# A change to a kernel

A Trainium2 kernel in raw Bass. Each change is traced through the code before it is run; then its result is given, and at the end why.

## The inputs

From the reference program:

~~~python
D_MODEL = 1024
BATCH = 1
SEQ = 512
DEPTH = 2
CHUNK = 64
Q_BLOCK = 128
EPS = 1e-6
NEG_INF = -1e30
MLA_HEADS = 8
QK_NOPE = 64
QK_ROPE = 32
V_HEAD = 64
Q_LORA = 256
KV_LORA = 128
ROPE_THETA = 10000.0
MLA_WIDTH = MLA_HEADS * V_HEAD
POOL_WINDOWS = (2, 4, 8, 16)
POOL_GROUPS = 4
POOL_GROUP_DIM = 64
POOL_WIDTH = POOL_GROUPS * POOL_GROUP_DIM
POOL_MAX_WIN = 16
SGU_BLOCK = 128
SGU_GROUPS = 4
SGU_GROUP_DIM = 64
SGU_WIDTH = SGU_GROUPS * SGU_GROUP_DIM
CONV_K = 3
CONV_WIDTH = 256
N_BRANCH = 4
D_FF = ((8 * D_MODEL + 3 * 256 - 1) // (3 * 256)) * 256
IN_SIZES = (Q_LORA, KV_LORA, QK_ROPE, POOL_WIDTH, SGU_WIDTH, SGU_WIDTH,
            CONV_WIDTH, CONV_WIDTH, CONV_WIDTH, N_BRANCH * D_MODEL)
IN_WIDTH = sum(IN_SIZES)
N_A = DEPTH // 2
N_B = DEPTH - N_A
LEFT_CHUNKS = 8
BAND = (LEFT_CHUNKS + 1) * CHUNK
PAD = LEFT_CHUNKS * CHUNK
D_RNN = D_MODEL
LRU_BLOCKS = 8
LRU_BW = D_RNN // LRU_BLOCKS
CONV_W = 4
LRU_C = 8.0
N_HEADS = 16
HEAD_DIM = D_MODEL // N_HEADS
def setup_inputs(seed=0):
    out = dict(first_inputs(seed))
    for name, value in second_inputs(seed + 1).items():
        if name != "x":
            out[name + "_2"] = value
    return out
def setup_inputs(seed=0):
    import zlib
    import numpy as np
    out = dict(_drawn_inputs(seed))
    spreads = {}
    factors = {'g_cq': 6.738,
     'g_ckv': 4.102,
     'a_norm_2': 4.298,
     'a_conv_b_2': 3.94,
     'a_b_gate_2': 8.0,
     'kv_norm_2': 8.0,
     'k_norm_2': 8.0,
     'b_norm_2': 8.0,
     'b_q_norm_2': 8.0,
     'b_rel_bias_2': 8.0}
    for name, (base, spread) in spreads.items():
        noise = np.random.default_rng([zlib.crc32(name.encode()), seed]).standard_normal(out[name].shape)
        drawn = base * np.exp(spread * noise) if base else spread * noise
        out[name] = __import__('jax').numpy.asarray(drawn.astype(out[name].dtype))
    for name, factor in factors.items():
        out[name] = (out[name] * factor).astype(out[name].dtype)
    return out
~~~

## The kernel

This version passes the check below. Parts that the changes do not touch are left out, as marked.

~~~python
import concourse.bass as bass
from concourse import mybir
from contextlib import ExitStack
F32 = mybir.dt.float32
F32R = mybir.dt.float32r
ALU = mybir.AluOpType
ACT = mybir.ActivationFunctionType
AX = mybir.AxisListType
P = 128
S = 512
D = 1024
DT = D // P
# ... lines 13 to 19 left out
HS = S // 2
S1_, S2_, S4_, S3_ = range(4)
COPY_G, COPY_R1, COPY_V, COPY_R2 = range(4)
BANK_Q, BANK_G, BANK_V, BANK_R = 4, 5, 6, 7
WSLOTS = 4
# ... lines 25 to 37 left out
QUARTERS = 4
STAGES = 2 * QUARTERS
PAIRS = 2 * (STAGES - 1)
# ... lines 41 to 67 left out
SPLIT, SRC, _at, _src = {}, {}, 0, 0
# ... lines 69 to 73 left out
    SPLIT[_n], SRC[_n] = _at, _src
# ... lines 75 to 77 left out
def build(nc, xT, w_all, vecs, cossin, win_fix, pool_w, sgu_wT, sgu_b, sgu_g, bias2, outT):
# ... lines 79 to 87 left out
    KB = 1024
    X = at("X", [P, DT, S], F32, room(16 * KB))
# ... lines 90 to 109 left out
    Y_hi = at("Y_hi", [P, 10, S], F32R, oy)
    Y_lo = at("Y_lo", [P, 10, S], F32R, oy + 20 * KB)
# ... lines 112 to 137 left out
    T_hi = at("T_hi", [P, 4, 4, HS], F32R, o1)
    T_raw = at("T_raw", [P, 4, 4, HS], F32, o1 + 16 * KB)
# ... lines 140 to 148 left out
    RS = at("RS", [P, S], F32, room(2 * KB))
# ... lines 150 to 170 left out
    with ctx:
        ps = ctx.enter_context(nc.psum_tensor("ps", [P, 8, S], F32))
# ... lines 173 to 175 left out
        w_hi_ready, w_lo_ready, w_used, unit_out = sem("w_hi_ready"), sem("w_lo_ready"), sem("w_used"), sem("unit_out")
        w_lo_half = sem("w_lo_half")
# ... lines 178 to 181 left out
        x_done = sem("x_done")
# ... lines 183 to 188 left out
        lo_ready = sem("lo_ready")
# ... lines 190 to 210 left out
        t_raw, t_sum, t_hi, t_lo_v, t_lo_g = sem("t_raw"), sem("t_sum"), sem("t_hi"), sem("t_lo_v"), sem("t_lo_g")
        st_sum, st_hi, st_lo = sem("st_sum"), sem("st_hi"), sem("st_lo")
        st_mm, st_copy, st_c, st_lin = sem("st_mm"), sem("st_copy"), sem("st_c"), sem("st_lin")
        d_mm, d_out = sem("d_mm"), sem("d_out")
# ... lines 215 to 276 left out
        def pair_at(n, i, w):
            return i * 4 + (PAIRS * n + w)
        def pair_unit(U0, i, w, j=0):
            return i * 16 + (U0 + 4 + 4 * w + j)
        def loads(u, c):
            return w_loaded[c % WSLOTS], (u - (c % WSLOTS)) * (16 // WSLOTS) + 16
        def sums_of(t, w, o, n=1):
            if w % 2 == 0:
                return t[0][:, o:o + n, :]
            return t[1 + o // 2][:, o % 2:o % 2 + n, :]
        def up_tile(w, j):
            return 4 * ((1 + w // 2) % 2) + 2 * (w % 2) + j
# ... lines 289 to 295 stand in the diff
            eng.dma_start(V[:], vecs).then_inc(consts_loaded, 16)
            eng.dma_start(w_raw[:, 0, :], w_all[0]).then_inc(w_loaded[0], 16)
            for k in range(DT):
                eng.dma_start(X[:, k, :], xT[k * P:(k + 1) * P, :]).then_inc(x_loaded[k], 16)
            for s in range(1, WSLOTS):
                eng.dma_start(w_raw[:, s, :], w_all[s]).then_inc(w_loaded[s], 16)
            eng.dma_start(CS[:], cossin).then_inc(tables_loaded, 16)
            eng.dma_start(winfix[:], win_fix).then_inc(tables_loaded, 16)
            with eng.Fori(1, NU // WSLOTS) as i:
                for s in range(WSLOTS):
                    eng.wait_ge(w_used, i * WSLOTS + (s - WSLOTS + 1))
                    eng.dma_start(w_raw[:, s, :], w_all[bass.ds(i * WSLOTS + s, 1)].rearrange("o p n -> (o p) n")).then_inc(w_loaded[s], 16)
            for k in range(DT):
                eng.wait_ge(x_done, XDONE["mlp1"] + k + 1)
                eng.dma_start(outT[k * P:(k + 1) * P, :], X[:, k, :]).then_inc(stored, 16)
            eng.wait_ge(stored, 16 * DT)
        @block.gpsimd
        def _(eng):
# ... lines 314 to 331 left out
            def low(u, s):
                eng.wait_ge(w_hi_ready, u + 1)
                nc.gpsimd.tensor_tensor(w_lo[:, s, 0:UNIT // 2], w_raw[:, s, 0:UNIT // 2], f(w_hi[:, s, 0:UNIT // 2]),
                                        ALU.subtract).then_inc(w_lo_half, 1)
                nc.gpsimd.tensor_tensor(w_lo[:, s, UNIT // 2:UNIT], w_raw[:, s, UNIT // 2:UNIT], f(w_hi[:, s, UNIT // 2:UNIT]),
                                        ALU.subtract).then_inc(w_lo_ready, 1)
            def lows(a, b):
                first, last = -(-a // WSLOTS), b // WSLOTS
# ... lines 340 to 346 left out
            def pooled(name):
# ... lines 348 to 358 left out
                eng.sem_inc(sq_pooled, 1)
            def low_pair(n, U0, i, w):
# ... lines 361 to 364 left out
                nc.gpsimd.tensor_tensor(w_lo[:, s1, S:UNIT], w_raw[:, s1, S:UNIT], f(w_hi[:, s1, S:UNIT]), ALU.subtract).then_inc(w_lo_half, 1)
                eng.wait_ge(st_sum, q * 4 + 4)
                nc.gpsimd.tensor_tensor(w_lo[:, s2, S:UNIT], w_raw[:, s2, S:UNIT], f(w_hi[:, s2, S:UNIT]), ALU.subtract).then_inc(w_lo_half, 1)
                nc.gpsimd.tensor_tensor(w_lo[:, s1, 0:S], w_raw[:, s1, 0:S], f(w_hi[:, s1, 0:S]), ALU.subtract).then_inc(w_lo_ready, 1)
                for m, o in enumerate((S1_, S2_, S4_, S3_)):
                    if m < 3:
                        eng.wait_ge(st_hi, q * 3 + (m + 1))
                    nc.gpsimd.tensor_tensor(sums_of(E_lo, w, o), sums_of(E_raw, w, o), f(E_hi[:, w % 2, o:o + 1, :]),
                                            ALU.subtract).then_inc(st_lo if m else w_lo_ready, 1)
            def low_mlp(n, U0):
                def low_tokens(t):
                    eng.wait_ge(t_hi, 4 * n + t + 2)
                    nc.gpsimd.tensor_tensor(T_lo[:, t, :, :], T_raw[:, t, :, :], f(T_hi[:, t, :, :]), ALU.subtract).then_inc(t_lo_g, 1)
                def window(i, w):
                    low_pair(n, U0, i, w)
                    if isinstance(i, int) and i == 0 and w == 0:
                        low_tokens(2)
                    for j in (2, 3):
                        low(pair_unit(U0, i, w, j), (U0 + j) % WSLOTS)
# ... lines 384 to 411 left out
            for h in range(H2):
                if h + 2 < H2:
                    widened(h + 2)
                eng.wait_ge(hi_ready, SPLIT["att2"] + h + 1)
                nc.gpsimd.tensor_tensor(of_tiles(Y_lo, h // 2, h), scaled2(h), f(of_tiles(Y_hi, h // 2, h)), ALU.subtract).then_inc(lo_ready, 1)
# ... lines 417 to 421 left out
        def _(act):
            def split_weights(u, c):
                if isinstance(u, int) and u >= NU:
                    return
                act.wait_ge(w_loaded[c % WSLOTS], (u - (c % WSLOTS)) * (16 // WSLOTS) + 16)
                nc.scalar.activation(w_hi[:, c % WSLOTS, :], w_raw[:, c % WSLOTS, :], ACT.Copy).then_inc(w_hi_ready, 1)
            def tick(u, c=None):
                split_weights(u + AHEAD, (u if c is None else c) + AHEAD)
            def norm_tile(name, src, ready, k, split, dst):
# ... lines 431 to 435 left out
                if on_pe:
                    nc.scalar.activation(dst(k), src(k), ACT.Copy, scale=v(name, k)).then_inc(hi_ready, 1)
# ... lines 438 to 444 left out
                if split:
                    nc.scalar.activation(dst(k), src(k), ACT.Copy, scale=v(name, k)).then_inc(hi_ready, 1)
# ... lines 447 to 553 left out
            for l in range(L1):
# ... lines 555 to 629 left out
                def ffn(size, off, u0, i, ticked=0, last=False, amid=()):
                    for j in range(size):
# ... lines 632 to 641 left out
                        nc.scalar.activation(Y_hi[:, j, :], XS[:, j % 2, :], ACT.Copy).then_inc(hi_ready, 1)
# ... lines 643 to 656 left out
            def rec_hi(k):
                act.wait_ge(src_ready, SRC["rec"] + k + 1)
                nc.scalar.activation(Y_hi[:, k, :], rec[:, k, :], ACT.Copy).then_inc(hi_ready, 1)
# ... lines 660 to 691 left out
            def lru_hi(k):
                act.wait_ge(src_ready, SRC["lru"] + k + 1)
                nc.scalar.activation(Y_hi[:, k, :], spare(k), ACT.Copy).then_inc(hi_ready, 1)
# ... lines 695 to 749 left out
            def tokens_split(n, k):
                nc.scalar.activation(T_raw[:, 0:3:2, k, :], X[:, k, :].rearrange("p (h c) -> p h c", c=HS), ACT.Copy,
                                     scale=v(f"mlp{n}", k)).then_inc(t_raw, 1)
# ... lines 753 to 757 left out
            def mlp(n, U0):
# ... lines 759 to 761 left out
                def hi_second(i, w):
                    u, c = pair_unit(U0, i, w), U0
                    act.wait_ge(*loads(u, c))
                    nc.scalar.activation(w_hi[:, c % WSLOTS, S:UNIT], w_raw[:, c % WSLOTS, S:UNIT], ACT.Copy).then_inc(w_hi_ready, 1)
                def hi_unit(i, w, j):
                    split_weights(pair_unit(U0, i, w, j), U0 + j)
                def hi_sum(i, w, o, m=1):
                    act.wait_ge(st_sum, pair_at(n, i, w) * 4 + (o + m))
                    nc.scalar.activation(E_hi[:, w % 2, o:o + m, :], sums_of(E_raw, w, o, m), ACT.Copy).then_inc(st_hi, 1)
                def copied(i, w, which):
                    q, u = pair_at(n, i, w), pair_unit(U0, i, w)
                    if which == COPY_G:
                        if not isinstance(q, int) or q:
                            act.wait_ge(st_lin, q * 2)
# ... lines 776 to 780 left out
                    b = {COPY_G: BANK_G, COPY_V: BANK_V}.get(which, BANK_R)
                    nc.scalar.activation(cp[:, which, :], ps[:, b, 0:HS], ACT.Copy).then_inc(st_copy, 1)
                def squared(i, w, a):
                    act.wait_ge(st_lin, pair_at(n, i, w) * 2 + (a + 1))
                    nc.scalar.activation(XS[:, a, :], fb[:, a, :], ACT.Square).then_inc(src_ready, 1)
                    nc.scalar.activation(Y_hi[:, up_tile(w, 1 - a), :], fb[:, a, :], ACT.Square).then_inc(hi_ready, 1)
                def relu(j):
                    act.wait_ge(w_used, U0 + j + 1)
                    nc.scalar.activation(fa[:, j % 2, :], ps[:, (U0 + j) % 4, :], ACT.Relu).then_inc(f_act, 1)
                def up_hi(j):
                    act.wait_ge(src_ready, SRC[f"mlp{n}"] + j + 1)
                    nc.scalar.activation(Y_hi[:, j, :], XS[:, j % 2, :], ACT.Copy).then_inc(hi_ready, 1)
                def window(i, w, last=False):
                    hi_unit(i, w, 3)
                    copied(i, w, COPY_G)
                    copied(i, w, COPY_R1)
                    copied(i, w, COPY_V)
                    if last:
                        hi_unit(i, w, 4)
                        hi_unit(i, w, 5)
                    else:
                        hi_second(i, w + 1)
                        hi_unit(i, w, 5)
                        hi_sum(i, w + 1, S1_)
                        hi_sum(i, w + 1, S2_)
                    copied(i, w, COPY_R2)
# ... lines 807 to 830 stand in the diff
                    window(0, w)
                with act.Fori(1, QUARTERS - 1) as i:
                    for w in range(4):
# ... lines 834 to 845 stand in the diff
            tick(UK)
            norm_root("kv_norm", D, by_token=True)
            def head_raw(i, u, b, dst, scale):
                act.wait_ge(w_used, u + 1)
                if i >= 2:
                    act.wait_ge(hn_mm, i - 1)
                nc.scalar.activation(SQ[:, i % 2, :], ps[:, b, :], ACT.Square)
                nc.scalar.activation(dst, ps[:, b, :], ACT.Copy, scale=scale).then_inc(hn_sq, 1)
            def head_root(i):
                act.wait_ge(hn_mean, i + 1)
                nc.scalar.activation(hn[:, 1, :], hn[:, 0, :], ACT.Sqrt).then_inc(hn_root, 1)
            def head_row(i):
# ... lines 858 to 860 left out
                nc.scalar.activation(XS[:, 0, :].rearrange("p (n d) -> p n d", d=HD2), hn[:, 2, :, None].to_broadcast([P, 8, HD2]), ACT.Copy).then_inc(hn_row, 1)
# ... lines 862 to 871 left out
            for u in range(UVV + 1, UVV + 8):
                tick(u)
                if u >= UVV + 5:
                    for k in range(2 * (u - UVV - 5), 2 * (u - UVV - 5) + 2):
                        act.wait_ge(w_used, u)
                        nc.scalar.activation(H_hi[:, k, :], X[:, k, :], ACT.Copy, scale=v("b_norm", k)).then_inc(hi_ready, 1)
            act.wait_ge(w_used, UVV + 8)
            for k in (6, 7):
                nc.scalar.activation(H_hi[:, k, :], X[:, k, :], ACT.Copy, scale=v("b_norm", k)).then_inc(hi_ready, 1)
# ... lines 881 to 900 left out
        def _(pe):
            MM = nc.tensor.matmul
            def three(out, wh, wl, xh, xl, start, stop, resumed=False):
                MM(out, wh, xh, start=start, stop=False, skip_group_check=resumed)
                MM(out, wh, xl, start=False, stop=False, skip_group_check=resumed)
                return MM(out, wl, xh, start=False, stop=stop, skip_group_check=resumed)
            def unit(u, c, out, xh, xl, tiles, free, ready=None, squares=None, step=1, made=lo_ready, by_half=False):
                pe.wait_ge(w_lo_half if by_half else w_lo_ready, u + 1)
                if free is not None:
                    pe.wait_ge(unit_out, free)
                s = c % WSLOTS
                for k in range(tiles):
                    if squares:
                        squares(k)
                    if ready is not None:
                        pe.wait_ge(made, ready + (step * (k + 1)))
                    if by_half and k == tiles // 2:
                        pe.wait_ge(w_lo_ready, u + 1)
                    m = three(out, w_hi[:, s, k * P:(k + 1) * P], w_lo[:, s, k * P:(k + 1) * P], xh(k), xl(k), k == 0, k == tiles - 1)
                m.then_inc(w_used, 1)
# ... lines 921 to 930 left out
            def in_pairs(u0, xh, xl, made, ready):
                for u in (u0, u0 + 1):
                    pe.wait_ge(w_lo_ready, u + 1)
                    pe.wait_ge(unit_out, u - 3)
                for k in range(DT):
                    pe.wait_ge(made, ready + k + 1)
                    first = product(u0, k, xh, xl)
                    second = product(u0 + 1, k, xh, xl)
                    if k == DT - 1:
                        first.then_inc(w_used, 1)
                        second.then_inc(w_used, 1)
            def together(u0, n, xh, xl, ready, summed, wide=5):
                for k in range(wide):
                    pe.wait_ge(hi_ready, ready + k + 1)
                    for u in range(u0, u0 + n):
                        if k == 0:
                            pe.wait_ge(w_lo_ready, u + 1)
                            pe.wait_ge(unit_out, u - 3)
                        high_products(u, k, xh)
                    pe.wait_ge(lo_ready, ready + k + 1)
                    for u in range(u0, u0 + n):
                        low_product(u, k, xl)
                for u in (u0, u0 + 1):
                    for k in range(wide, DT - 1):
                        pe.wait_ge(lo_ready, ready + k + 1)
                        product(u, k, xh, xl)
                sum_seven(summed)
                pe.wait_ge(lo_ready, ready + DT)
# ... lines 959 to 965 left out
            def join_late(u0, n, xh, xl, ready, wide=5, late=1):
                last = u0 + n - 1
                pe.wait_ge(w_lo_ready, last)
                pe.wait_ge(unit_out, last - 4)
                for k in range(wide):
                    pe.wait_ge(lo_ready, ready + k + 1)
                    for u in range(u0, last):
                        product(u, k, xh, xl)
                    if k == late:
                        pe.wait_ge(w_lo_ready, last + 1)
                        pe.wait_ge(unit_out, last - 3)
# ... lines 977 to 980 left out
                for u in range(u0, u0 + n):
                    for k in range(wide, DT):
                        if u == u0:
                            pe.wait_ge(lo_ready, ready + k + 1)
# ... lines 985 to 987 left out
            Yh, Yl = (lambda k: Y_hi[:, k, :]), (lambda k: Y_lo[:, k, :])
# ... lines 989 to 1115 left out
            def slot(l, h):
# ... lines 1117 to 1135 left out
                pe.wait_ge(w_lo_ready, u + 1)
                if h == 0:
                    pe.wait_ge(lo_ready, SPLIT[f"conv{l}"] + 2)
# ... lines 1139 to 1147 left out
                if h % 2:
                    pe.wait_ge(pt_a, g + 1)
                    pe.wait_ge(pt_v, g + 1)
                    if h > 1:
                        pe.wait_ge(lo_ready, SPLIT[f"att{l}"] + h // 2)
                    values(h - 1)
                gate(0)
            def attended(l):
                for q in range(U_YA):
                    u = first_units(l)["ya"] + q
                    pe.wait_ge(w_lo_ready, u + 1)
                    for e in range(2):
                        o = YA0 + 2 * q + e
                        freed(l, o)
                        for k in range(4):
                            if q == 0 and e == 0:
                                pe.wait_ge(lo_ready, SPLIT[f"att{l}"] + k + 1)
# ... lines 1165 to 1171 left out
            for l in range(L1):
# ... lines 1173 to 1208 left out
                pe.wait_ge(lo_ready, SPLIT[f"pool{l}"] + 2)
# ... lines 1210 to 1212 left out
                pe.wait_ge(w_lo_ready, u + 1)
# ... lines 1214 to 1250 left out
            def gates(q):
                u = U_GATE[q // 2]
                pe.wait_ge(w_lo_ready, u + 1)
# ... lines 1254 to 1258 left out
                for n in (2 * q, 2 * q + 1):
                    pe.wait_ge(lo_ready, SPLIT["rec"] + n + 1)
                    for e in range(2):
                        c0 = (2 * (n % 4) + e) * P
                        m = three(ps[:, 4 + 2 * (n % 2) + e, :], w_hi[:, u % 4, c0:c0 + P], w_lo[:, u % 4, c0:c0 + P], Y_hi[:, n, :], Y_lo[:, n, :], True, True)
# ... lines 1264 to 1275 left out
            join_late(UAO, 3, Yh, Yl, SPLIT["lru"])
            gemm(UAO + 3, DT - 3, Yh, Yl)
            def half_product(bank, wh, wl, xh, xl, fresh=True):
                for k in range(4):
                    c = slice(k * P, (k + 1) * P)
                    m = three(ps[:, bank, 0:HS], wh[:, c], wl[:, c], xh(k), xl(k), fresh and k == 0, k == 3, not fresh)
                return m
            def tokens(t):
                return (lambda k: T_hi[:, t, k, :]), (lambda k: T_lo[:, t, k, :])
            def half_of_h(k0, h):
                r = slice(h * HS, (h + 1) * HS)
                return (lambda k: H_hi[:, k0 + k, r]), (lambda k: H_lo[:, k0 + k, r])
            def mlp(n, U0):
                def slot_part(c, a):
                    s = c % WSLOTS
# ... lines 1291 to 1360 stand in the diff
                if i:
                    pe.wait_ge(hn_mean, i)
                else:
                    pe.wait_ge(eps_ready, 1)
                for j in range(4):
                    m = MM(ps[:, 7, 2 * j:2 * j + 2], SQ[:, i % 2, j * P:(j + 1) * P], ones64[:, 0:P:HD2], start=True, stop=True)
                m.then_inc(hn_mm, 1)
            def head_turn(i):
                pe.wait_ge(hn_row, i + 1)
                if i:
# ... lines 1371 to 1382 left out
            unit(UK, UK, ps[:, UK % 4, :], Hh, Hl, 8, UK - 1, SPLIT["kv_norm"])
# ... lines 1384 to 1389 left out
            for t in range(1, 8):
                if t >= 4:
                    pe.wait_ge(hn_sq, t - 3)
                unit(UK + t, UK + t, ps[:, t % 4, :], Hh, Hl, 8, UK + t - 3 if t < 4 else None, squares=between(t))
            for half in range(2):
                for q in range(4):
                    u = UVV + 4 * half + q
                    pe.wait_ge(w_lo_ready, u + 1)
# ... lines 1398 to 1402 left out
                    for k in range(2):
                        wh, wl = w_hi[:, u % 4, k * S:(k + 1) * S], w_lo[:, u % 4, k * S:(k + 1) * S]
# ... lines 1405 to 1410 left out
                        for i in range(4):
                            t = slice(i * P, (i + 1) * P)
                            first, last = q == 0 and k == 0, q == 3 and k == 1
# ... lines 1414 to 1439 left out
        def _(dve):
            VE = nc.vector
            links = [0]
            def link(ins):
                links[0] += 1
                ins.then_inc(chain, 1)
                dve.wait_ge(chain, links[0])
            def out_of(u):
                dve.sem_inc(unit_out, 1)
# ... lines 1449 to 1457 left out
            def root(name, dst):
                n, b, pb, t, on_pe = NORMS[name]
                dve.wait_ge(std_ready, n + 1)
                return VE.reciprocal(dst, SQ[:, 0 if on_pe else (b + t) % 2, :])
            def lo_gain(split, k, src, gain, hi, lo):
                dve.wait_ge(hi_ready, SPLIT[split] + k + 1)
                VE.scalar_tensor_tensor(lo, src, gain, f(hi), ALU.mult, ALU.subtract).then_inc(lo_ready, 1)
                dve.wait_ge(lo_ready, SPLIT[split] + k + 1)
# ... lines 1466 to 1473 left out
            def post_norm(p, name, then, split):
# ... lines 1475 to 1481 left out
                for k in range(DT):
                    VE.tensor_tensor(X[:, k, :], X[:, k, :], ps[:, 4, :], ALU.add).then_inc(x_done, 1)
                    dve.wait_ge(x_done, XDONE[name] + k + 1)
# ... lines 1485 to 1488 left out
            def scaled_out(u, dst):
                dve.wait_ge(w_used, u + 1)
                VE.tensor_tensor(dst, ps[:, u % 4, :], RS[:], ALU.mult).then_inc(unit_out, 1)
# ... lines 1492 to 1496 left out
            def moved(h):
# ... lines 1498 to 1504 left out
                VE.scalar_tensor_tensor(kept_pair(h, 1), ps[:, 2:4, S - w[1]:S], 1.0, rel_bias[:, hs, 2 * P - w[1]:2 * P], ALU.mult, ALU.add).then_inc(s_free, 1)
# ... lines 1506 to 1519 left out
            def attention(heads):
                def scaled(h):
                    dve.wait_ge(pv_done, 2 * H1 + h + 1)
                    if h >= 2:
                        dve.wait_ge(lo_ready, SPLIT["att2"] + h - 1)
# ... lines 1525 to 1620 left out
            def attended(l):
                def low(m):
                    dve.wait_ge(merged_hi, l * DT + m + 1)
                    VE.tensor_tensor(M_lo[:, m, :], XS[:, m % 2, :], f(M_hi[:, m, :]), ALU.subtract).then_inc(merged_lo, 1)
                    dve.wait_ge(merged_lo, l * DT + m + 1)
# ... lines 1626 to 1644 left out
            for l in range(L1):
# ... lines 1646 to 1741 left out
                def ffn(size, u0, i, off, lk, last=False):
# ... lines 1743 to 1772 left out
                    if last:
                        dve.sem_inc(sq_added, 1)
# ... lines 1775 to 1789 left out
            def rec_out(k):
                dve.wait_ge(w_used, U_REC[k] + 1)
                VE.tensor_tensor(recp[:, k, 3:515], ps[:, (B2 + k) % 4, :], RS[:], ALU.mult).then_inc(unit_out, 1)
                dve.wait_ge(unit_out, U_REC[k] + 1)
                if k == 7:
                    dve.sem_inc(unit_out, 1)
            def conv(k):
# ... lines 1797 to 1799 left out
                VE.scalar_tensor_tensor(rec[:, k, :], recp[:, k, 0:S], v("a_conv", k), tapped(k), ALU.mult, ALU.add).then_inc(src_ready, 1)
# ... lines 1801 to 1803 left out
            def gelu_out(n):
                dve.wait_ge(w_used, U_GELU[n] + 1)
                VE.tensor_tensor(gelu_g[:, n, :], ps[:, n % 4, :], RS[:], ALU.mult).then_inc(gelu_in, 1)
                dve.wait_ge(gelu_in, n + 1)
                dve.sem_inc(unit_out, 1)
                if n == 1:
                    dve.sem_inc(unit_out, 1)
# ... lines 1811 to 1814 left out
            def spread(n):
                dve.wait_ge(lru_sq, n + 1)
                VE.scalar_tensor_tensor(lru_t[:, n, :], spare(n) if n >= 4 else lru_u[:, n, :], 1.0, lru_t[:, n, :], ALU.add, ALU.mult).then_inc(lru_sum, 1)
# ... lines 1818 to 1883 left out
            def add_to_x(u, k, name):
                dve.wait_ge(w_used, u + 1)
                VE.tensor_tensor(X[:, k, :], X[:, k, :], ps[:, u % 4, :], ALU.add).then_inc(x_done, 1)
                dve.wait_ge(x_done, XDONE[name] + k + 1)
                dve.sem_inc(unit_out, 1)
            def token_sums(n, k):
# ... lines 1890 to 1896 left out
                if k == 3:
                    i.then_inc(t_sum, 1)
# ... lines 1899 to 1904 left out
            def mlp(n, U0):
                def low_tokens(t, h):
                    dve.wait_ge(t_hi, 4 * n + h)
                    VE.tensor_tensor(T_lo[:, t, :, :], T_raw[:, t, :, :], f(T_hi[:, t, :, :]), ALU.subtract).then_inc(t_lo_v, 1)
                def up(j):
                    dve.wait_ge(f_act, L1 * FT + 4 * n + j + 1)
                    dve.sem_inc(unit_out, 1)
# ... lines 1912 to 1914 left out
                    dve.wait_ge(src_ready, SRC[f"mlp{n}"] + j + 1)
                    dve.wait_ge(hi_ready, k0)
                    VE.tensor_tensor(Y_lo[:, j, :], XS[:, j % 2, :], f(Y_hi[:, j, :]), ALU.subtract).then_inc(lo_ready, 1)
                    dve.wait_ge(lo_ready, k0)
                def weight_sum(i, w, o):
                    q, c = pair_at(n, i, w), U0
                    second, first = c % WSLOTS, (c + 1) % WSLOTS
                    a21, a22 = w_raw[:, second, None, 0:S], w_raw[:, second, None, S:UNIT]
                    a11, a12 = w_raw[:, first, None, 0:S], w_raw[:, first, None, S:UNIT]
                    s1, s2 = sums_of(E_raw, w, S1_), sums_of(E_raw, w, S2_)
                    if o == S1_:
                        if not isinstance(q, int) or q >= 2:
                            dve.wait_ge(st_mm, q * 4 - 4)
                        dve.wait_ge(*loads(pair_unit(U0, i, w), c))
                        x = VE.tensor_tensor(s1, a21, a22, ALU.add)
                    elif o == S2_:
                        dve.wait_ge(*loads(pair_unit(U0, i, w, 1), c + 1))
                        dve.wait_ge(st_sum, q * 4 + 1)
                        x = VE.tensor_tensor(s2, s1, a11, ALU.subtract)
                    elif o == S4_:
                        dve.wait_ge(st_sum, q * 4 + 2)
                        x = VE.tensor_tensor(sums_of(E_raw, w, S4_), a12, s2, ALU.subtract)
                    else:
                        x = VE.tensor_tensor(sums_of(E_raw, w, S3_), a11, a21, ALU.subtract)
                    x.then_inc(st_sum, 1)
                def c11(i, w):
                    dve.wait_ge(st_copy, pair_at(n, i, w) * 4 + 2)
                    VE.tensor_tensor(fa[:, 0, 0:HS], ps[:, BANK_Q, 0:HS], cp[:, COPY_R1, :], ALU.add).then_inc(st_c, 1)
                def c12(i, w):
                    q = pair_at(n, i, w)
                    dve.wait_ge(st_copy, q * 4 + 4)
                    dve.wait_ge(st_mm, q * 4 + 3)
                    VE.tensor_tensor(fa[:, 0, HS:S], ps[:, BANK_V, 0:HS], cp[:, COPY_R2, :], ALU.add).then_inc(st_c, 1)
                def c2(i, w):
                    dve.wait_ge(st_mm, pair_at(n, i, w) * 4 + 4)
                    VE.tensor_tensor(fa[:, 1, HS:S], ps[:, BANK_R, 0:HS], cp[:, COPY_V, :], ALU.add).then_inc(unit_out, 1)
                    VE.tensor_tensor(fa[:, 1, 0:HS], ps[:, BANK_R, 0:HS], cp[:, COPY_G, :], ALU.add).then_inc(unit_out, 1)
                def linear(i, w, a):
                    if a:
                        dve.wait_ge(unit_out, pair_unit(U0, i, w, 3))
                    else:
                        dve.wait_ge(st_c, pair_at(n, i, w) * 2 + 2)
                    VE.scalar_tensor_tensor(fb[:, a, :], fa[:, a, :], 0.0, RS[:], ALU.max, ALU.mult).then_inc(st_lin, 1)
                def low(i, w, a):
                    k = up_tile(w, 1 - a)
                    dve.wait_ge(hi_ready, i * 8 + (SPLIT[f"mlp{n}"] + 4 + 2 * w + a + 1))
                    VE.tensor_tensor(Y_lo[:, k, :], XS[:, a, :], f(Y_hi[:, k, :]), ALU.subtract).then_inc(lo_ready, 1)
                def down(i, w, d):
                    m = 4 * (w % 2) + d
                    if d % 2:
                        dve.wait_ge(w_used, pair_unit(U0, i, w, 2 + d // 2) + 1)
# ... lines 1966 to 2020 stand in the diff
            mlp(0, UM0)
            dve.wait_ge(std_ready, NORMS["kv_norm"][0] + 1)
            e2 = hn[:, 3, :].rearrange("p (j n) -> p j n", n=2)
            for q in range(2):
                i = VE.tensor_scalar(e2[:, :, q:q + 1], ps[:, 7, 0:4].rearrange("p (j n) -> p j n", n=1), EPS / D, EPS * EPS, ALU.mult, ALU.add)
                if q == 0:
                    link(i)
            i.then_inc(eps_ready, 1)
            dve.wait_ge(eps_ready, 1)
            link(VE.reciprocal(st[:, 0, 8:12], st[:, 1, 8:12]))
            def head_mean(i):
                dve.wait_ge(hn_mm, i + 1)
                VE.scalar_tensor_tensor(hn[:, 0, :], ps[:, 7, 0:8], 1.0 / HD2, hn[:, 3, :], ALU.mult, ALU.add).then_inc(hn_mean, 1)
# ... lines 2034 to 2040 left out
            def head_scaled(i, dst, gain):
# ... lines 2042 to 2044 left out
                dve.sem_inc(unit_out, 1)
# ... lines 2046 to 2065 left out
            def v_out(half):
                for q in range(3):
                    dve.sem_inc(unit_out, 1)
                for i_ in range(4):
                    link(VE.tensor_scalar(V2[:, i_, half * S:(half + 1) * S], ps[:, V_BANK[half][i_], :], st[:, 0, 8 + i_:9 + i_], None, ALU.mult))
                dve.sem_inc(unit_out, 1)
# ... lines 2072 to 2100 left out
def lay_out(inp):
# ... lines 2102 to 2104 left out
    def cols(c):
        return slice(c, c + P)
    K8 = range(DT)
    units = []
    def unit(parts):
        u = np.zeros((P, UNIT), np.float32)
        at = 0
        for b in parts:
            u[:, at:at + b.shape[1]] = b
            at += b.shape[1]
        units.append(u)
    def column(w, c, rows=K8):
        return [w[r * P:(r + 1) * P][:, c] for r in rows]
    kr = np.r_[320:384, 384:416, 400:416, 384:400]
    for l in range(L1):
# ... lines 2120 to 2131 left out
        for m in range(DT):
# ... lines 2133 to 2135 left out
            unit([x for n in ("w_br_b", "w_br_c", "w_br_d") for x in column(inp[n][l], c, range(2))])
            if m + 1 < H1:
                head(m + 1)
            unit(column(w, cols(1952 + m * P)))
        for q in range(U_YA):
            unit([x for m in (2 * q, 2 * q + 1) for x in column(inp["w_br_a"][l], cols(m * P), range(4))])
        for m in range(DT):
            unit(column(inp["w_out"][l], cols(m * P)))
        t = 0
        for size in CHUNKS:
            for j in range(t, t + size):
                unit(column(inp["w_ffn_gate"][l], cols(j * P))), unit(column(inp["w_ffn_up"][l], cols(j * P)))
            for m in range(DT):
                unit(column(inp["w_ffn_down"][l], cols(m * P), range(t, t + size)))
            t += size
    w = inp["a_w_in_2"][0]
    for m in range(8, 16):
        unit(column(w, cols(m * P)))
    for m in range(8):
        if m in (0, 2):
            unit([inp["a_w_gate_2"][0, n] for n in range(2 * m, 2 * m + 4)])
        unit(column(w, cols(m * P)))
    for m in range(DT):
        unit(column(inp["a_w_out_2"][0], cols(m * P)))
    def mlp(l):
        up, down = inp["w_up_2"][l], inp["w_down_2"][l]
        def downs(e, ms):
            for m in ms:
                unit(column(down, cols(m * P), range(4 * e, 4 * e + 4)) + column(down, cols((m + 1) * P), range(4 * e, 4 * e + 4)))
        for j in range(4):
            unit(column(up, cols(j * P)))
        for e in range(1, STAGES):
# ... lines 2168 to 2175 stand in the diff
    for half in range(2):
        for q in range(4):
            unit(column(inp["w_kv_2"], slice(D + half * S, D + (half + 1) * S), range(2 * q, 2 * q + 2)))
    for m in range(DT):
        unit(column(inp["b_w_q_2"][0], cols(m * P)))
    for m in range(DT):
        unit(column(inp["b_w_o_2"][0], cols(m * P)))
    mlp(1)
    assert len(units) == NU
    vecs = np.zeros((P, NV), np.float32)
# ... lines 2186 to 2188 left out
    for l in range(L1):
# ... lines 2190 to 2192 left out
        put(f"mlp{l}", inp["mlp_norm_2"][l])
# ... lines 2194 to 2228 left out
~~~

## The check

Each version is built for the chip and then run in the instruction-level simulator with its race detector on. The run must end, and the outputs must be finite and agree with the reference within bounds. A version can fail by a data race, a semaphore race, a deadlock, NaN or inf, wrong values, a read of memory that it has not written, or a refusal by the build. The simulator fills memory that was never written with NaN and refuses most reads of bytes that still belong to an earlier tile.

## Change 1, to the kernel above

~~~diff
--- before.py
+++ after.py
@@ -289,7 +289,9 @@
         def down_tile(w, j):
             return 4 * ((w // 2) % 2) + j
         def down_half(n, i, w, d):
-            return i * 8 + ((2 * PAIRS + 4) * n + 2 * w + d // 2 + 1)
+            return i * 8 + ((2 * PAIRS + 1) * n + 2 * w + d // 2 + 1)
+        def half_out(n, i, w, d):
+            return i * 8 + ((2 * PAIRS - 2) * n + 2 * w + d // 2 + 1)
         block = ctx.enter_context(nc.Block())
         @block.sync
         def _(eng):
@@ -807,24 +809,29 @@
                     if not last:
                         hi_sum(i, w + 1, S4_, 2)
                     squared(i, w, 0)
-                    hi_unit(i, w, 6)
+                    if not last:
+                        hi_unit(i, w, 6)
                     squared(i, w, 1)
+                def hi_tokens(*ts):
+                    act.wait_ge(t_sum, n + 1)
+                    for t in ts:
+                        nc.scalar.activation(T_hi[:, t, :, :], T_raw[:, t, :, :], ACT.Copy).then_inc(t_hi, 1)
                 relu(0)
-                act.wait_ge(t_sum, n + 1)
-                for t in (3, 0, 1, 2):
-                    nc.scalar.activation(T_hi[:, t, :, :], T_raw[:, t, :, :], ACT.Copy).then_inc(t_hi, 1)
                 tick(U0 + 1)
+                hi_tokens(3, 0)
+                relu(1)
                 up_hi(0)
-                relu(1)
                 hi_second(0, 0)
                 hi_unit(0, 0, 1)
                 hi_sum(0, 0, S1_)
                 hi_sum(0, 0, S2_)
+                hi_tokens(1)
                 hi_sum(0, 0, S4_, 2)
                 up_hi(1)
                 relu(2)
                 hi_unit(0, 0, 2)
                 up_hi(2)
+                hi_tokens(2)
                 relu(3)
                 up_hi(3)
                 for w in range(4):
@@ -834,12 +841,12 @@
                         window(i, w)
                 window(QUARTERS - 1, 0)
                 window(QUARTERS - 1, 1, True)
-                split_weights(U0 + 63, U0 + 63)
-                if n == 0:
-                    for k in range(7):
+                split_weights(U0 + 62, U0 + 62)
+                for k in range(7):
+                    if n == 0:
                         x_tile("kv_norm", "mlp0")(k)
-                        if k in (1, 3):
-                            tick(U0 + 62 + k // 2)
+                    if k in (1, 3, 5):
+                        split_weights(U0 + 63 + k // 2, U0 + 63 + k // 2)
             mlp(0, UM0)
             act.dma_start(rel_bias[:], bias2).then_inc(bias_loaded, 16)
             x_tile("kv_norm", "mlp0")(DT - 1)
@@ -1291,70 +1298,87 @@
                     return w_hi[:, s, a * S:(a + 1) * S], w_lo[:, s, a * S:(a + 1) * S]
                 def sum_part(w, o):
                     return E_hi[:, w % 2, o, :], sums_of(E_lo, w, o)[:, 0, :]
-                def down(c, a, b, y0):
+                def down(c, a, b, y0, start=True, stop=True):
                     wh, wl = slot_part(c, a)
                     for k in range(4):
                         r = slice(k * P, (k + 1) * P)
-                        m = three(ps[:, b, :], wh[:, r], wl[:, r], Y_hi[:, y0 + k, :], Y_lo[:, y0 + k, :], k == 0, k == 3)
+                        m = three(ps[:, b, :], wh[:, r], wl[:, r], Y_hi[:, y0 + k, :], Y_lo[:, y0 + k, :], start and k == 0, stop and k == 3)
                     return m
-                def window(i, w):
+                def window(i, w, first=False, last=False):
                     u, q = pair_unit(U0, i, w), pair_at(n, i, w)
                     c, y0 = U0, down_tile(w, 0)
                     later = not isinstance(q, int) or q > 0
+                    def half_down(d):
+                        j = 2 + d // 2
+                        if d == 0:
+                            pe.wait_ge(unit_out, u)
+                            if w % 2 == 0:
+                                pe.wait_ge(lo_ready, i * 8 + (SPLIT[f"mlp{n}"] + 4 + 2 * w))
+                        pe.wait_ge(w_lo_ready if d % 2 else w_lo_half, u + j + 1)
+                        down(c + j, d % 2, d, y0).then_inc(w_used if d % 2 else d_mm, 1)
                     pe.wait_ge(w_lo_half, u + 1)
                     if later:
                         pe.wait_ge(st_c, q * 2)
                     half_product(BANK_Q, *slot_part(c + 1, 1), *half_of_h(4, 0))
                     pe.wait_ge(w_lo_half, u + 2)
+                    if first:
+                        pe.wait_ge(t_lo_v, 2 * n + 1)
                     half_product(BANK_G, *slot_part(c, 1), *tokens(3)).then_inc(w_used, 1)
                     pe.wait_ge(w_lo_ready, u + 1)
                     if later:
                         pe.wait_ge(st_lin, q * 2)
                     half_product(BANK_R, *slot_part(c + 1, 0), *half_of_h(0, 0)).then_inc(w_used, 1)
                     pe.wait_ge(w_lo_ready, u + 2)
+                    if first:
+                        pe.wait_ge(t_lo_v, 2 * n + 2)
                     half_product(BANK_V, *sum_part(w, S1_), *tokens(0)).then_inc(st_mm, 1)
-                    pe.wait_ge(w_lo_half, u + 3)
-                    pe.wait_ge(unit_out, u)
-                    if w % 2 == 0:
-                        pe.wait_ge(lo_ready, i * 8 + (SPLIT[f"mlp{n}"] + 4 + 2 * w))
-                    down(c + 2, 0, 0, y0).then_inc(d_mm, 1)
+                    if not (first or last):
+                        half_down(0)
                     pe.wait_ge(st_lo, q * 3 + 1)
                     pe.wait_ge(st_copy, q * 4 + 2)
+                    if first:
+                        pe.wait_ge(t_lo_g, 2 * n + 1)
                     half_product(BANK_R, *sum_part(w, S2_), *tokens(1), fresh=False).then_inc(st_mm, 1)
                     pe.wait_ge(st_lo, q * 3 + 2)
                     pe.wait_ge(st_copy, q * 4 + 3)
                     half_product(BANK_V, *sum_part(w, S4_), *half_of_h(4, 1), fresh=False).then_inc(st_mm, 1)
-                    pe.wait_ge(w_lo_ready, u + 3)
-                    down(c + 2, 1, 1, y0).then_inc(w_used, 1)
+                    if not (first or last):
+                        half_down(1)
                     pe.wait_ge(st_lo, q * 3 + 3)
                     pe.wait_ge(st_copy, q * 4 + 4)
+                    if first:
+                        pe.wait_ge(t_lo_g, 2 * n + 2)
                     half_product(BANK_R, *sum_part(w, S3_), *tokens(2), fresh=False).then_inc(st_mm, 1)
-                    pe.wait_ge(w_lo_half, u + 4)
-                    down(c + 3, 0, 2, y0).then_inc(d_mm, 1)
-                    pe.wait_ge(w_lo_ready, u + 4)
-                    down(c + 3, 1, 3, y0).then_inc(w_used, 1)
+                    if not last:
+                        for d in range(0 if first else 2, 4):
+                            half_down(d)
                 for j in range(4):
                     unit(U0 + j, U0 + j, ps[:, (U0 + j) % 4, :], Hh, Hl, 8, U0 + j - 3, None if j else SPLIT[f"mlp_in{n}"])
                     if j == 0:
                         norm(f"mlp{n}")
-                pe.wait_ge(t_lo_v, 2 * (n + 1))
-                pe.wait_ge(t_lo_g, 2 * (n + 1))
                 for w in range(4):
-                    window(0, w)
+                    window(0, w, first=w == 0)
                 with pe.Fori(1, QUARTERS - 1) as i:
                     for w in range(4):
                         window(i, w)
-                for w in range(2):
-                    window(QUARTERS - 1, w)
-                for f_ in range(4):
-                    u = U0 + 60 + f_
-                    pe.wait_ge(unit_out, u - 1)
-                    if f_ == 0:
-                        pe.wait_ge(lo_ready, SPLIT[f"mlp{n}"] + 32)
-                    pe.wait_ge(w_lo_half, u + 1)
-                    down(u, 0, 2 * (f_ % 2), 4).then_inc(d_mm, 1)
-                    pe.wait_ge(w_lo_ready, u + 1)
-                    down(u, 1, 2 * (f_ % 2) + 1, 4).then_inc(w_used, 1)
+                window(QUARTERS - 1, 0)
+                window(QUARTERS - 1, 1, last=True)
+                u, q = U0 + 56, pair_at(n, QUARTERS - 1, 1)
+                pe.wait_ge(unit_out, u)
+                pe.wait_ge(w_lo_half, u + 3)
+                down(u + 2, 0, 0, 0, stop=False)
+                pe.wait_ge(w_lo_ready, u + 3)
+                down(u + 2, 1, 1, 0, stop=False).then_inc(w_used, 1)
+                pe.wait_ge(lo_ready, SPLIT[f"mlp{n}"] + 32)
+                for c, banks in ((u + 3, (2, 3)), (u + 4, (BANK_Q, BANK_G)), (u + 5, (0, 1))):
+                    if c == u + 4:
+                        pe.wait_ge(st_lin, q * 2 + 2)
+                    pe.wait_ge(w_lo_half, c + 1)
+                    down(c, 0, banks[0], 4, start=c < u + 5).then_inc(d_mm, 1)
+                    pe.wait_ge(w_lo_ready, c + 1)
+                    down(c, 1, banks[1], 4, start=c < u + 5).then_inc(w_used, 1)
+                unit(u + 6, u + 6, ps[:, 2, :], Yh, Yl, 8, u + 3)
+                unit(u + 7, u + 7, ps[:, 3, :], Yh, Yl, 8, u + 4)
             mlp(0, UM0)
             def head_sums(i):
                 pe.wait_ge(hn_sq, i + 1)
@@ -1966,55 +1990,63 @@
                     else:
                         dve.wait_ge(d_mm, down_half(n, i, w, d))
                     VE.tensor_tensor(X[:, m, :], X[:, m, :], ps[:, d, :], ALU.add).then_inc(unit_out if d % 2 else d_out, 1)
-                def window(i, w):
+                def window(i, w, first=False, last=False):
                     c11(i, w)
-                    if not isinstance(i, int) or i < QUARTERS - 1 or w == 0:
+                    if not last:
                         weight_sum(i, w + 1, S1_)
                         weight_sum(i, w + 1, S2_)
-                        down(i, w, 0)
+                        if not first:
+                            down(i, w, 0)
                         weight_sum(i, w + 1, S4_)
                         weight_sum(i, w + 1, S3_)
-                    else:
-                        down(i, w, 0)
                     c12(i, w)
                     linear(i, w, 0)
-                    down(i, w, 1)
+                    if not (first or last):
+                        down(i, w, 1)
                     low(i, w, 0)
                     c2(i, w)
                     linear(i, w, 1)
-                    dve.wait_ge(d_out, down_half(n, i, w, 0))
+                    if last:
+                        low(i, w, 1)
+                        return
+                    if first:
+                        down(i, w, 0)
+                        down(i, w, 1)
+                    dve.wait_ge(d_out, half_out(n, i, w, 0))
                     down(i, w, 2)
                     low(i, w, 1)
                     down(i, w, 3)
-                    dve.wait_ge(d_out, down_half(n, i, w, 2))
+                    dve.wait_ge(d_out, half_out(n, i, w, 2))
                     dve.wait_ge(unit_out, pair_unit(U0, i, w, 4))
-                link(root(f"mlp{n}", RS[:]))
                 token_sums(n, 2)
                 token_sums(n, 3)
+                link(root(f"mlp{n}", RS[:]))
                 up(0)
+                for o in (S1_, S2_):
+                    weight_sum(0, 0, o)
                 low_tokens(3, 1)
-                for o in (S1_, S2_, S4_, S3_):
+                for o in (S4_, S3_):
                     weight_sum(0, 0, o)
                 low_tokens(0, 2)
                 up(1)
                 up(2)
                 up(3)
                 for w in range(4):
-                    window(0, w)
+                    window(0, w, first=w == 0)
                 with dve.Fori(1, QUARTERS - 1) as i:
                     for w in range(4):
                         window(i, w)
                 window(QUARTERS - 1, 0)
-                window(QUARTERS - 1, 1)
-                for m in range(8):
-                    u = U0 + 60 + m // 2
-                    if m % 2:
-                        dve.wait_ge(w_used, u + 1)
+                window(QUARTERS - 1, 1, last=True)
+                for m, b in enumerate((2, 3, BANK_Q, BANK_G, 0, 1, 2, 3)):
+                    if m < 6 and m % 2 == 0:
+                        dve.wait_ge(d_mm, down_half(n, QUARTERS - 1, 1, 0) + m // 2)
                     else:
-                        dve.wait_ge(d_mm, down_half(n, QUARTERS - 1, 2, 0) + m // 2)
-                    VE.tensor_tensor(X[:, m, :], X[:, m, :], ps[:, m % 4, :], ALU.add).then_inc(x_done, 1)
+                        dve.wait_ge(w_used, U0 + (60 + m // 2 if m < 6 else 57 + m))
+                    VE.tensor_tensor(X[:, m, :], X[:, m, :], ps[:, b, :], ALU.add).then_inc(x_done, 1)
                     dve.wait_ge(x_done, XDONE[f"mlp{n}"] + m + 1)
-                    dve.sem_inc(unit_out if m % 2 else d_out, 1)
+                    if m not in (2, 4):
+                        dve.sem_inc(unit_out, 1)
                     if n == 0:
                         add_squares("kv_norm", m)
                         x_lo("kv_norm", "kv_norm", m)
@@ -2168,8 +2200,10 @@
             for h in range(2):
                 for j in range(2):
                     unit(column(up, cols((4 * e + 2 * h + j) * P)))
-                downs(e - 1, (4 * h, 4 * h + 2))
-        downs(STAGES - 1, (0, 2, 4, 6))
+                downs(e - 1, (4 * h, 4 * h + 2)[:1 if e == STAGES - 1 and h else 2])
+        downs(STAGES - 1, (0, 2, 4))
+        for m in (6, 7):
+            unit(column(down, cols(m * P), range(4 * STAGES - 8, 4 * STAGES)))
     mlp(0)
     for m in range(DT):
         unit(column(inp["w_kv_2"], cols(m * P)))
~~~

### Trace

1. The diff, hunk by hunk:
 - `down_half` now uses `2*PAIRS+1` per layer. New `half_out` uses `2*PAIRS-2`. These index d_mm and d_out.
 - ACT window: `hi_unit(i, w, 6)` is skipped in the last window. `T_hi` splits move into `hi_tokens` and are interleaved with relu and hi_sum (t_hi).
 - ACT tail: w_hi splits for U0+62 to U0+65.
 - PE: `down` gains start and stop. `half_down` is new. The first window delays down products 0 and 1 and the last omits all four. A new tail uses banks 0 to 5, then two 8-tile units into banks 2 and 3.
 - DVE: the first window runs `down` 0 and 1 after `linear(i, w, 1)`. The last window has no downs. The tail reads eight banks and increments unit_out except for m in (2, 4).
 - `lay_out`: the last units are repacked.

2. Layout against the PE tail. STAGES = 8 and PAIRS = 14. In stage e=7 the units are U0+52..53 ups, 54..55 downs of stage 6 (m 0..3), 56..57 ups, 58 downs of stage 6 (m 4,5). Then 59, 60 and 61 hold stage 7 for m (0,1), (2,3), (4,5). Units 62 and 63 hold m 6 and 7 with rows 24..31, eight tiles each, which fills UNIT. That makes 64 units as before.
 The PE runs 58 into banks 0,1 (`stop=False`), 59 into 2,3, 60 into 4,5, 61 into 0,1 with `start=False`, then 62 and 63 into 2 and 3. DVE's `(2, 3, BANK_Q, BANK_G, 0, 1, 2, 3)` matches m 0..7. Does the split group in banks 0,1 lose its sum? By the Trainium skill's PSUM page, a matmul without first_mm adds where the bit is set, and no other group opens in those banks in between. Closed.

3. Y tiles. `up_tile` for w = 0,1 gives tiles 4..7 and for w = 2,3 gives 0..3, so stage 6 is in 0..3 and stage 7 in 4..7. `unit(u + 6, ... Yh, Yl, 8, ...)` reads rows 24..31 in that order. Closed.

4. d_mm and d_out. Thirteen windows give two d_mm each, and the tail gives three: 29 = 2*14+1. d_out gets 13*2 = 26 = 2*14-2. The tail's first wait is `down_half(n, 3, 1, 0)` = 24+2+1 = 27, the first tail increment after 26. Both new formulas agree with the counts.

5. Tokens. t_hi order is 3, 0, 1, 2. `low_tokens(3, 1)` waits 4n+1 and `low_tokens(0, 2)` waits 4n+2. GpSimd's `t_hi, 4 * n + t + 2` gives 3 for t=1 and 4 for t=2. The PE's four `first` waits stand before tokens(3), (0), (1) and (2) respectively. Closed, apart from GpSimd lines left out.

6. Tail use of banks 4 and 5. The PE waits `st_lin, q * 2 + 2`, which needs `linear(.., 1)`. DVE's c12 earlier waited for all four copies, and linear 0 waited `st_c, ... * 2 + 2`, so c11 and the COPY_G read have ended. No conflict with those readers.

7. unit_out in the DVE windows. Let B be its value when window (i, w) begins and u = `pair_unit(U0, i, w)`. The passing code increments once in `down(i, w, 1)` and twice in c2, then linear a=1 does `dve.wait_ge(unit_out, pair_unit(U0, i, w, 3))`, that is u+3. That wait must cover the second c2 write of `fa[:, 1, :]`, which linear reads at once. With B greater than u it could pass before that write ended; with B less than u it would never pass. So B = u, which also agrees with the window's closing wait for u+4. For the first window u = U0+4, after the four increments of `up`.

8. Does the changed first window still reach that value? With `first=True`, `if not (first or last): down(i, w, 1)` is skipped, so the order is c11, weight sums, c12, linear 0, low 0, c2, linear 1. Then come `if first: down(i, w, 0)` and `down(i, w, 1)`. Before linear 1, c2 adds two: U0+6. The wait asks `pair_unit(U0, 0, 0, 3)` = U0+7. The missing increment belongs to `down(0, 0, 1)`, which sits behind this wait on the same queue.

9. Can something else supply it? Every printed unit_out increment is on the DVE: `out_of`, the `then_inc(unit_out, 1)` calls, the `then_inc(unit_out if d % 2 else d_out, 1)` in `down`, and the `dve.sem_inc(unit_out, ...)` calls. The changed prologue moves `link(root(...))` and weight sums but adds none; `up(j)` is unaltered. `linear` is printed whole, is outside the diff, and takes no first or last argument. No printed line closes this.

10. Are the preceding steps reachable? c2 needs `st_mm` = 4, from the PE's S3 product, which precedes `half_down` in the first window and needs st_copy, st_lo and tokens, none dependent on linear 1. So DVE arrives at the wait. The PE's own `unit_out, u` wait is U0+4, already met, so its four downs can run, but their reader never starts.

11. The last window has the same shortfall: B = U0+56, c2 gives U0+58, and linear 1 waits U0+59, while the tail increments come later. The tail itself adds six (m 0, 1, 3, 5, 6, 7), reaching U0+64, and `unit(u + 6, ..., u + 3)` waits U0+59, met after m=0. So the total balances; only the position of linear's wait does not.

12. Weighing. Layout, banks, d_mm, d_out and tokens agree. The fault met first is in `mlp(0)`, window (0, 0): DVE waits for U0+7 with unit_out at U0+6, and only its own later instruction can raise it. ACT's `squared(i, w, 1)` then waits on st_lin for ever, and the other engines follow. It holds on every schedule, so a deadlock is forecast.

Verdict before the run: it deadlocks (chance of passing: 4 in 100).

### Result

The version deadlocked.

~~~text
DeadlockException: Deadlock detected!
simulate(): machine quiescent with 48 timeline(s) still parked — deadlock:
  core 0 I-13194: parked on SemWait { wait: SyncWait { sync_type: semaphore, id: 194, ant_name: Some("st_lin"), wait_mode: sem_ge_imm, wait_value: Some(2), wait_reg: None }, receive_overhead_ns: 29 }
  core 0 I-13212: 
~~~

## Trying a fix

Steps 7, 8 and 11 found this. `st_lin` at 1, parked for 2, is ACT's `squared(0, 0, 1)` awaiting `linear(0, 0, 1)`, held for U0+7 at U0+6. The message is cut after I-13212. The wait must ask one less in both windows that lack the earlier `down(i, w, 1)`.

~~~diff
--- before.py
+++ after.py
@@ -1974,7 +1974,7 @@
                     VE.tensor_tensor(fa[:, 1, HS:S], ps[:, BANK_R, 0:HS], cp[:, COPY_V, :], ALU.add).then_inc(unit_out, 1)
                     VE.tensor_tensor(fa[:, 1, 0:HS], ps[:, BANK_R, 0:HS], cp[:, COPY_G, :], ALU.add).then_inc(unit_out, 1)
-                def linear(i, w, a):
+                def linear(i, w, a, j=3):
                     if a:
-                        dve.wait_ge(unit_out, pair_unit(U0, i, w, 3))
+                        dve.wait_ge(unit_out, pair_unit(U0, i, w, j))
                     else:
                         dve.wait_ge(st_c, pair_at(n, i, w) * 2 + 2)
@@ -2006,5 +2006,5 @@
                     low(i, w, 0)
                     c2(i, w)
-                    linear(i, w, 1)
+                    linear(i, w, 1, 2 if first or last else 3)
                     if last:
                         low(i, w, 1)
~~~

The first window then waits for U0+6 and the last for U0+58, exactly the values after both increments of `c2`, so both halves of `fa[:, 1, :]` are still covered. Ordinary windows keep U0-relative count 3. No increment moves, and the tail still ends at U0+64. The remaining risk is a second fault in the new tail, likely in GpSimd lines left out or in the open accumulation groups of banks 0 and 1. Chance of passing: 80 in 100.

The patched version passed the check.

The run confirms that both shortened waits are met and the new tail completes; the patched version was not run on a chip. The patch cures the fault and gives up nothing of the change; no run tested any hunk alone. "is ACT's `squared(0, 0, 1)`" is not shown: the PE's window (0, 1) waits for the same count. "must ask one less" is too strong: an earlier increment would also end the hang. "U0-relative count 3" is wrong: the 3 counts from the window's own first unit, `pair_unit(U0, i, w)`.

## Why change 1 failed

The rule comes from the code: a `wait_ge` that only a later instruction on the same queue can satisfy never ends. Before the change, the early `down(i, w, 1)` supplied one of the three increments in every window, so `pair_unit(U0, i, w, 3)` was exact.

A chip would hang as well (not run), since no printed line on another engine raises `unit_out`.

The trace in hindsight. The forecast was right, and steps 7 and 8 decided it. Step 1's "reads eight banks" is wrong: the tail makes eight reads of six banks, with banks 2 and 3 read twice. Step 11's second shortfall was never reached in the failing run; `first or last` in the patched version covers it. The pass leaves the hunks of steps 2 to 6 unaltered and settles their doubts in the simulator only, the GpSimd lines that step 5 left open included.

To carry over. When a change moves or drops an incrementing instruction in some loop trips, recount every wait on that semaphore from its old place to its new one, or every later wait where it is dropped, helper functions outside the diff included, trip by trip.
